# A change to a kernel

A Trainium2 kernel in raw Bass. Each change is traced through the code before it is run; then its result is given, and at the end why.

## The inputs

From the reference program:

~~~python
D_MODEL = 2048
BATCH = 1
SEQ = 128
DEPTH = 1
DEC_BATCH = 1
DEC_SEQ = 128
PAST_LEN = 128
GRID_W = 64
GLA_W = D_MODEL // 2
CONV_W = D_MODEL - GLA_W
GLA_HEADS = 4
DV_HEAD = GLA_W // GLA_HEADS
DK_HEAD = DV_HEAD // 2
GLA_DK = GLA_HEADS * DK_HEAD
GATE_RANK = 16
GATE_TAU = 16.0
CHUNK = 64
CONV_K = 31
N_EXPERTS = 16
N_GROUPS = 4
EXPERTS_PER_GROUP = N_EXPERTS // N_GROUPS
TOP_K = 2
MOE_FF = D_MODEL // 2
EXPERT_BLOCK = 128
DEEPNORM_ALPHA = (2 * DEPTH) ** 0.25
DEEPNORM_BETA = (8 * DEPTH) ** -0.25
EPS = 1e-5
V_START = 2 * GLA_DK
V_END = V_START + GLA_W
SPLIT_POINTS = (GLA_DK, 2 * GLA_DK, V_END, V_END + GLA_W, V_END + GLA_W + GATE_RANK, V_END + GLA_W + 2 * GATE_RANK)
IN_COLS = SPLIT_POINTS[-1] + 2 * CONV_W
kernel_name = 'hybrid_gla_conformer_moe_diffusion_step'
~~~

The reference program's inputs, by name, type and shape:

~~~text
x_prompt: float32 [1, 128, 2048]
x_sample: float32 [1, 128, 2048]
state_gla: float32 [1, 1, 2, 4, 128, 256]
c: float32 [1, 2048]
c_ctx: float32 [2048]
w_mod: float32 [1, 2048, 12288]
b_mod: float32 [1, 12288]
w_in: float32 [1, 2048, 5152]
w_gate_up: float32 [1, 2, 16, 512]
b_gate: float32 [1, 2, 512]
gla_norm_g: float32 [1, 1024]
w_dw: float32 [1, 31, 1024]
b_dw: float32 [1, 1024]
conv_ln_g: float32 [1, 1024]
conv_ln_b: float32 [1, 1024]
w_out: float32 [1, 2048, 2048]
ln1_g: float32 [1, 2048]
ln1_b: float32 [1, 2048]
ln2_g: float32 [1, 2048]
ln2_b: float32 [1, 2048]
w_router: float32 [2048, 16]
b_router: float32 [16]
w_e_gate: float32 [1, 16, 2048, 1024]
w_e_up: float32 [1, 16, 2048, 1024]
w_e_down: float32 [1, 16, 1024, 2048]
~~~

## The kernel

This version passes the check below. Parts that the changes do not touch are left out, as marked.

~~~python
from contextlib import ExitStack
import concourse.bass as bass
from concourse import mybir
ALU = mybir.AluOpType
ACT = mybir.ActivationFunctionType
F32 = mybir.dt.float32
I32 = mybir.dt.int32
U32 = mybir.dt.uint32
AX = mybir.AxisListType
P = 128
G = 2
D = 2048
KT = D // P
BANK = 512
NQ = D // BANK
HEADS, DK, DV = 4, 128, 256
# ... lines 17 to 30 left out
SLOTS = 8
DEEP = 12
UNIT = 2048
SEG_UNITS = KT
PASS_UNITS = 8
PASSES_IN = 5
PASS_COL = (4128, 3104, 0, 1024, 2048)
# ... lines 38 to 47 stand in the diff
C_SUM = C_SEL + 8 * P
C_KEY = C_SUM + 2
# ... lines 50 to 53 left out
def hybrid_step(nc, x_prompt, x_sample, state_gla, c, c_ctx, w_mod, b_mod, w_in, w_gate_up, b_gate,
# ... lines 55 to 57 left out
    with ExitStack() as ctx:
# ... lines 59 to 61 left out
        def sem(name):
            return ctx.enter_context(nc.semaphore(name))
        ps = [ctx.enter_context(nc.psum_tensor(f"bank{i}", [P, BANK], F32)) for i in range(8)]
        ring = sb("ring", [P, SLOTS, UNIT])
        xres = sb("xres", [P, G, D])
        hT = sb("hT", [P, KT, G * P])
        arena = sb("arena", [P, 5 * 2048])
        work = sb("work", [P, 10720])
# ... lines 70 to 78 left out
        rt = sb("rt", [P, 14, 32])
        extra = sb("extra", [P, 4, NE * MAX_EXTRA])
        steps = sb("steps", [P, 5, NSTEP + 1], I32)
        def part(t, at, *dims):
            n = 1
            for d in dims:
                n *= d
            v = t[:, at:at + n]
            if len(dims) == 2:
                return v.rearrange("p (a b) -> p a b", a=dims[0])
            if len(dims) == 3:
                return v.rearrange("p (a b c) -> p a b c", a=dims[0], b=dims[1])
            return v
        modrow = part(late, 0, 4, BANK)
        lnrow = part(late, UNIT, 2, BANK)
        condT = part(late, UNIT + 1024, KT, 32)
# ... lines 95 to 105 left out
        wgu = part(arena, 5120, 2, BANK)
        taprow = part(arena, 4096, 1024)
        posb = part(arena, 6144, D)
        rows = arena[0:88, 8192:8192 + P]
        h2 = part(arena, 0, G, D)
        g2b = part(arena, 4096, G, D)
        g1b = part(arena, 4096, G, D)
        yf = part(arena, 8192, D)
        kTt = part(work, 0, 2, HEADS, P)
        kdec = part(work, 1024, 2, BANK)
        attnT = part(work, 2048, 2, HEADS, P)
        qTt = part(work, 3072, 2, HEADS, P)
        smid = part(work, 4096, 2, HEADS, DV)
        sig = part(work, 4096, G, 1024)
        s0 = part(work, 6144, 2, HEADS, DV)
# ... lines 121 to 127 stand in the diff
        XT = part(work, 0, KT, CAP)
        hs = part(work, 2048, 2, BANK)
        hh = part(work, 3072, 2, BANK)
        lng = part(work, 4096, D)
        lnb = part(work, 6144, D)
        junk = part(work, 8192, BANK)
        hT8 = part(work, 8192, FT, P)
        hTs = part(work, 8192, 4, 2 * ONE)
        places = part(work, 9216, 4 * P)
        place3 = part(work, 10560, P)
        hTs3 = part(work, 8704, 4, 2 * ONE)
        wselT3 = part(arena, 9728, G, P)
# ... lines 140 to 147 left out
        before = const[:, C_BEFORE:C_BEFORE + P]
# ... lines 149 to 158 left out
        slot = [sem(f"slot{i}") for i in range(DEEP)]
        used = sem("weights_used")
        s_zero = sem("zeroed")
        s_const, s_rows, s_tap, s_wz, s_wgu, s_s0, s_wr, s_bmod, s_ln, s_lnb, s_ln2 = [
            sem(n) for n in ("const_in", "rows_in", "taps_in", "wz_in", "wgu_in", "s0_in", "router_in",
                             "bmod_in", "ln1_in", "ln1_bcast_in", "ln2_bcast_in")]
        s_sum = sem("sum_columns_in")
        s_cond, s_ident, cond_ps = [sem(n) for n in ("cond_in", "ident_in", "cond_ps")]
        s_x = [sem("x_prompt_in"), sem("x_sample_in")]
        silu_c = sem("cond_silu")
        rows_ps, tap_ps, cond_rdy, tap_rdy, xpos = [sem(n) for n in (
            "rows_ps", "tap_ps", "cond_ready", "tap_ready", "pos_added")]
        xT_ps, xT_ev, part_ev, col_ps, bcol_rdy, col_rdy, h_dve, h_act = [sem(n) for n in (
# ... lines 172 to 177 stand in the diff
        uT_ps, uT_ev, conv_c, back_ps, back_var, back_sd, back_ev = [sem(n) for n in (
            "uT_ps", "uT_evacuated", "conv_chain", "conv_back_ps", "conv_var", "conv_sd", "conv_normed")]
        a_ps, a_exp, a_rdy, at_ps, at_ev, kv_ps, kv_ev, kv2_ps, o_ps, o_sq, o_rdy = [sem(n) for n in (
            "decays_ps", "decays_exp", "qk_decayed", "attn_ps", "attn_masked", "kv_ps", "state_mid", "kv2_ps",
            "o_ps", "o_rms", "o_ready")]
        fin_rdy, state_out = sem("final_state_ready"), sem("state_out")
        yT_ps, yT_ev, cT_ps, cT_ev = [sem(n) for n in ("yT_ps", "yT_evacuated", "cT_ps", "cT_evacuated")]
        g1_in, mod2_in, row2, g1_row, mod2_row = [sem(n) for n in (
            "g1_broadcast", "ln1_mod_broadcast", "ln1_mod_rows", "g1_rows_kept", "ln1_mod_rows_kept")]
        m_ev, half_out, ln_v, ln_s, xn_rdy, h2_rdy, h2T_ps, h2T_v, h2T_s, lg_ps = [sem(n) for n in (
            "m_evacuated", "out_proj_prompt", "ln1_var", "ln1_sd", "x_normed", "h2_ready", "h2T_ps", "h2T_dve", "h2T_act", "logits_ps")]
        lmax, lexp, sel_rdy, rk_ps, tab_rdy = [sem(n) for n in (
            "logit_max", "logit_exp", "selected", "rank_ps", "steps_ready")]
        dch, ach = sem("dve_chain"), sem("act_chain")
        st_sel, st_gath, st_wTp, st_wN, st_xv, st_cmb, st_add = [sem(n) for n in (
            "step_selected", "step_gather_ps", "step_wT_ps", "step_wT", "step_x", "step_combine_ps", "step_added")]
        bk_a, bk_v, bk_hTp, bk_hT, bk_y = [sem(n) for n in (
            "block_gate", "block_up", "block_hT_ps", "block_hT", "block_y")]
        places_rdy, g2_row, g2_in = [sem(n) for n in ("places_ready", "g2_rows_kept", "g2_broadcast")]
        x1_rdy, added, t_var, t_sd, out_s = [sem(n) for n in (
            "x1_ready", "all_steps_added", "tail_var", "tail_sd", "out_done")]
        t_out = [sem("y_prompt_ready"), sem("y_sample_ready")]
        pch = sem("pool_chain")
        wmod2, win2, wout2 = w_mod[0], w_in[0], w_out[0]
# ... lines 202 to 208 stand in the diff
            eng.wait_ge(tab_rdy, 1)
# ... lines 210 to 222 left out
        block = ctx.enter_context(nc.Block())
# ... lines 224 to 238 stand in the diff
                        unit(ring[:, n % SLOTS, :].rearrange("p (i n) -> p i n", i=4),
                             wmod2[u * 512:(u + 1) * 512, s * D + qb * BANK:s * D + (qb + 1) * BANK]
                             .rearrange("(i p) n -> p i n", i=4))
            def wide_pass(w, col, us=range(PASS_UNITS), seg=None, kt0=0):
                for i, u in enumerate(us):
                    unit(ring[:, n % SLOTS, :].rearrange("p (i n) -> p i n", i=2),
# ... lines 245 to 248 left out
            for qb in range(1, NQ):
# ... lines 250 to 258 left out
            def expert(t, e, first=False):
                for i in range(STEP_UNITS):
                    sl = i % DEEP
                    r = i // 2
                    if i < 16:
                        w = w_e_gate if i % 2 == 0 else w_e_up
                        src = w[0, e, r * 256:(r + 1) * 256, :].rearrange("(i p) n -> p i n", i=2)
                        dst = buffer(sl).rearrange("p (i n) -> p i n", i=2)
                    else:
# ... lines 268 to 280 stand in the diff
            sp.wait_ge(tab_rdy, 2)
            with sp.Fori(0, MAX_EXTRA) as j:
                go = sp.value_load(steps[0:1, 3, bass.ds(j + NE, 1)], min_val=0, max_val=1)
                eo = sp.value_load(steps[0:1, 0, bass.ds(j + NE, 1)], min_val=0, max_val=NE - 1)
                with sp.If(go > 0):
# ... lines 286 to 292 stand in the diff
                for d in range(2):
# ... lines 294 to 305 stand in the diff
            pool.wait_ge(tab_rdy, 2)
            for g in range(G):
                nc.gpsimd.tensor_tensor(xres[:, g, :], xres[:, g, :], lng, ALU.mult).then_inc(pch, 1)
            for g in range(G):
                pool.wait_ge(pch, g + 1)
                nc.gpsimd.tensor_tensor(xres[:, g, :], xres[:, g, :], lnb, ALU.add).then_inc(x1_rdy, 1)
# ... lines 312 to 315 left out
        def _(act):
            n = 0
            def link(ins):
                nonlocal n
                n += 1
                ins.then_inc(ach, 1)
                act.wait_ge(ach, n)
# ... lines 323 to 332 left out
            act.dma_start(rows[56:88, :], r128(b_mod[0, 0:2 * D])).then_inc(s_rows, 16)
# ... lines 334 to 337 left out
            for kt in range(KT):
                q, j = divmod(kt, NQ)
                act.wait_ge(col_rdy, q + 1)
                nc.scalar.activation(hT[:, kt, P:2 * P], hT[:, kt, P:2 * P], ACT.Identity,
                                     bias=modcol[:, 0, q, j, 1:2], scale=modcol[:, 1, q, j, 1:2]).then_inc(h_act, 1)
            act.dma_start(wz, win2[:, Z_COL:Z_COL + 32].rearrange("(k p) n -> p k n", p=P)).then_inc(s_wz, 16)
            act.dma_start(const[:, P:C_SEL], table[:, P:C_SEL]).then_inc(s_const, 16)
# ... lines 345 to 351 stand in the diff
            for i, w in enumerate((ln1_g, ln1_b)):
                for g in range(G):
                    act.dma_start(lnrow[g:97 + g:32, i, :], w[0].rearrange("(q j) -> q j", q=NQ)).then_inc(s_ln, 16)
            for d in range(2):
                act.dma_start(wgu[RANK * d:RANK * d + RANK, d, :], w_gate_up[0, d]).then_inc(s_wgu, 16)
            act.dma_start(wgu[2 * RANK:2 * RANK + 1, :, :], b_gate).then_inc(s_wgu, 16)
            def evac(p, dst, func):
                act.wait_ge(used, pass_end(p))
                for g in range(G):
                    for hf in range(2):
                        nc.scalar.activation(dst[:, g, hf * BANK:(hf + 1) * BANK],
# ... lines 363 to 369 left out
            def gates(g, banks):
                if g == 0:
                    act.wait_ge(gate_rdy, 2)
                for d in range(2):
                    dst = gg[:, g, d, :]
                    act.wait_ge(gate_ps, 2 * (1 - g) + d + 1)
                    nc.scalar.activation(grelu[:, d, :], ps[banks[d]][:, :], ACT.Relu, scale=-1.0).then_inc(gate_out, 1)
                    link(nc.scalar.activation(dst, ps[banks[d]][:, :], ACT.Abs))
                    link(nc.scalar.activation(dst, dst, ACT.Exp, scale=-1.0))
# ... lines 379 to 396 stand in the diff
                for g in range(G):
                    act.dma_start(scratch[place, g].rearrange("(q j) -> q j", q=NQ),
                                  modrow[g:97 + g:32, place, :]).then_inc(signal, 16)
# ... lines 400 to 413 stand in the diff
                                         ACT.Exp).then_inc(a_exp, 1)
# ... lines 415 to 460 left out
            for g in range(G):
                nc.scalar.activation(rt[:, 1, g * NE:(g + 1) * NE], rt[:, 0, g * NE:(g + 1) * NE], ACT.Exp,
# ... lines 463 to 467 left out
            for g in range(G):
                for q in range(NQ):
                    act.dma_start(g2q[32 * q:32 * q + 32, g, :],
                                  scratch[3, g, q * BANK:(q + 1) * BANK].partition_broadcast(32)).then_inc(g2_in, 16)
            act.wait_ge(x1_rdy, 2)
            act.dma_start(lng, ln2_g[0].partition_broadcast(P)).then_inc(s_ln2, 16)
            act.dma_start(lnb, ln2_b[0].partition_broadcast(P)).then_inc(s_ln2, 16)
            def up_done(t):
                act.wait_ge(used, t * STEP_UNITS + (PRE_UNITS + 16))
            def down_done(t):
                act.wait_ge(used, t * STEP_UNITS + (PRE_UNITS + 24))
            def one(t):
                up_done(t)
                nc.scalar.copy(hs[:, 0, :], ps[0][:, :]).then_inc(bk_a, 1)
                act.wait_ge(bk_hTp, t * 3 + 1)
# ... lines 483 to 517 left out
        def _(pe):
            n = 0
            mm = nc.tensor.matmul
            tr = nc.tensor.transpose
            def arrive():
                pe.wait_ge(slot[n % SLOTS], 16 * (n // SLOTS + 1))
# ... lines 524 to 526 left out
            def seg_units(bank, kts):
                nonlocal n
                for kt in kts:
                    arrive()
                    for q in range(NQ):
                        last = mm(ps[bank][seg_slice(q), :], condT[:, kt, :],
# ... lines 533 to 538 stand in the diff
                    if qb:
                        pe.wait_ge(part_ev, 2 * qb - 1 + s)
                    elif s:
                        x_transposed(0)
                    for u in range(4):
                        arrive()
                        for i in range(4):
                            last = mm(ps[4 + s][seg_slice(i), :], condT[:, 4 * u + i, :],
                                      ring[:, n % SLOTS, i * BANK:(i + 1) * BANK], start=(u == 0), stop=(u == 3))
                        last.then_inc(used, 1)
                        n += 1
            def x_transposed(g):
# ... lines 551 to 554 left out
                for b in range(4):
                    if g:
                        pe.wait_ge(xT_ev, b + 1)
                    for i in range(4):
                        kt = 4 * b + i
# ... lines 560 to 571 left out
            def wide_pass(bank, us=range(PASS_UNITS), before=None, after=None):
                nonlocal n
                for u in us:
                    arrive()
                    for i in range(2):
                        kt = 2 * u + i
# ... lines 578 to 584 left out
                    last.then_inc(used, 1)
# ... lines 586 to 612 left out
            pe.wait_ge(col_rdy, NQ)
# ... lines 614 to 616 left out
            def gates(g, banks):
                for d in range(2):
                    mm(ps[banks[d]][:, :], zT[:, g * P:(g + 1) * P], wgu[:, d, :], start=True, stop=True).then_inc(gate_ps, 1)
# ... lines 620 to 629 left out
            for p in range(1, PASSES_IN):
                def free_bank(k):
# ... lines 632 to 639 left out
                    if p == 3 and k == 0:
# ... lines 641 to 655 stand in the diff
                        pe.wait_ge(s_wgu, 48)
# ... lines 657 to 664 stand in the diff
                        else:
                            pe.wait_ge(back_ev, 1)
                        for cc in range(CC):
                            last = tr(ps[BACK_BANKS[g][cc // 4]][:, (cc % 4) * P:(cc % 4 + 1) * P], convacc[:, cc, g, :], ident)
# ... lines 669 to 673 left out
            def segment_part(k):
                seg_units(0, range((0, 3, 6, 9, 12)[k], (3, 6, 9, 12, 16)[k]))
            def decays(gi, g):
# ... lines 677 to 683 stand in the diff
                for d in range(2):
                    for h in range(HEADS):
                        last = mm(ps[2 + d][:, h * P:(h + 1) * P], gg[:, g, d, h * P:(h + 1) * P], incl[d],
                                  start=True, stop=True)
                    last.then_inc(a_ps, 1)
                for d in range(2):
                    mm(ps[4 + d][:, :], rest[d], gg[:, g, d, :], start=True, stop=True).then_inc(a_ps, 1)
                for i in range(2):
                    for h in range(HEADS):
                        last = tr(ps[6 + i][:, h * P:(h + 1) * P], qk[:, g, i * 512 + h * P:i * 512 + (h + 1) * P], ident)
                    last.then_inc(a_ps, 1)
# ... lines 695 to 710 left out
            def outputs(gi, g):
# ... lines 712 to 715 left out
                for h in range(HEADS):
# ... lines 717 to 722 left out
                    mm(o, attnT[:, 1, h, :], v, start=False, stop=False)
                    for i, (d, ch, st) in enumerate(parts):
                        r = slice(HALF * ch, HALF * ch + HALF)
                        last = mm(o[r, :], qTt[:, d, h, r], st[:, d, h, :], start=False,
# ... lines 727 to 729 left out
            def conv_transposed(i):
# ... lines 731 to 733 left out
                for k in range(4):
# ... lines 735 to 742 stand in the diff
            segment_part(1)
# ... lines 744 to 749 left out
            decays(1, 0)
# ... lines 751 to 757 left out
            for i in range(G * 8):
                g, kt = divmod(i, 8)
# ... lines 760 to 764 left out
            def h2_transposed(g):
                pe.wait_ge(h2_rdy, g + 1)
                for b in range(4):
                    if g:
                        pe.wait_ge((h2T_v, h2T_s)[b % 2], b // 2 + 1)
                    for i in range(4):
                        kt = 4 * b + i
# ... lines 772 to 782 left out
            for g in range(G):
                for u in range(PASS_UNITS):
                    at = (n + u) % SLOTS
                    pe.wait_ge(slot[at], 16 * ((n + u) // SLOTS + 1))
                    for i in range(2):
                        kt = 2 * u + i
# ... lines 789 to 794 left out
                    if g == 1:
                        last.then_inc(used, 1)
# ... lines 797 to 814 left out
            def unit_in(t, i):
                sl = i % DEEP
                pe.wait_ge(slot[sl], t * 32 + 16 * ((PRE_UNITS // SLOTS if sl < SLOTS else 0) + i // DEEP + 1))
# ... lines 818 to 824 left out
            def up(t, *parts, rest=False):
                pe.wait_ge(st_xv, t * 4 + 4)
                for i in range(16):
# ... lines 828 to 841 left out
                    for c0, rows, place in parts:
                        for k in range(2):
                            kt = 2 * (i // 2) + k
# ... lines 845 to 849 left out
                    last.then_inc(used, 1)
                pe.wait_ge(st_sel, t + 2)
            def down(t, *parts):
                pe.wait_ge(bk_hT, t * 2 + 2)
                for i in range(FT):
# ... lines 855 to 861 left out
                    last.then_inc(used, 1)
# ... lines 863 to 871 left out
            def one(t):
# ... lines 873 to 877 left out
                for j in range(G * NQ):
# ... lines 879 to 886 left out
                    mm(ps[j][:, :], wselT[r, g, :], yf[r, g * BANK:(g + 1) * BANK], start=True, stop=True).then_inc(st_cmb, 1)
# ... lines 888 to 903 left out
            def three(t):
# ... lines 905 to 917 left out
                for j in range(G * NQ):
# ... lines 919 to 922 left out
                    mm(ps[j][:, :], wselT3[r, g, :], yf[r, 2 * BANK:3 * BANK], start=False, stop=True).then_inc(st_cmb, 1)
            def four(t):
# ... lines 925 to 936 left out
                for j in range(G * NQ):
                    g, q = divmod(j, NQ)
                    mm(ps[j][:, :], wselT[:, g, :], yf[:, q * BANK:(q + 1) * BANK], start=True, stop=True).then_inc(st_cmb, 1)
# ... lines 940 to 947 left out
        def _(dve):
            n = 0
            v = nc.vector
            def link(ins):
                nonlocal n
                n += 1
                ins.then_inc(dch, 1)
                dve.wait_ge(dch, n)
            link(v.memset(small[:, 63:64], EPS))
            dve.wait_ge(s_zero, 1)
# ... lines 958 to 960 left out
            def part_out(qb, s):
                dve.wait_ge(used, (10 * qb - 2 if qb else 0) + 4 * (s + 1))
# ... lines 963 to 967 left out
            def x_out(g):
                if g:
                    dve.wait_ge(s_x[1], 32)
                    v.tensor_tensor(xres[:, 1, :], xres[:, 1, :], posb, ALU.add).then_inc(xpos, 1)
# ... lines 972 to 982 left out
            v.tensor_scalar(bcol[:, 1], ps[6][:, 72:88].rearrange("p (a c) -> p a c", a=NQ),
                            1.0, None, ALU.add).then_inc(bcol_rdy, 1)
            dve.wait_ge(bcol_rdy, 1)
            dve.wait_ge(xT_ev, 8)
            for qb in range(NQ):
# ... lines 988 to 990 left out
                v.tensor_tensor(modcol[:, :, qb], ps[6][:, 0:16].rearrange("p (s j c) -> p s j c", s=2, j=NQ),
                                bcol[:, :, qb].unsqueeze(3).broadcast_to([P, 2, NQ, G]), ALU.add).then_inc(col_rdy, 1)
                dve.wait_ge(col_rdy, qb + 1)
                for j in range(NQ):
# ... lines 995 to 1000 stand in the diff
            dve.wait_ge(xpos, 1)
            for i in range(4):
                g, hf = divmod(i, 2)
# ... lines 1004 to 1009 stand in the diff
                v.tensor_copy(uT[:, 4 * (i % 2):4 * (i % 2) + 4, g, PAD:PAD + P],
                              ps[U_BANKS[i]][:, :].rearrange("p (c t) -> p c t", c=4)).then_inc(uT_ev, 1)
            dve.wait_ge(uT_ev, 4)
            done = 0
            for c0 in range(0, CC, 2):
                for k in range(TAPS):
                    for cc in (c0, c0 + 1):
                        src = uT[:, cc, :, k:k + P]
                        if k == 0:
                            last = v.tensor_scalar(convacc[:, cc], src, tapT[:, cc, 0:1], tapT[:, cc, TAPS:TAPS + 1],
                                                   ALU.mult, ALU.add)
                        else:
                            dve.wait_ge(conv_c, done - 1)
                            last = v.scalar_tensor_tensor(convacc[:, cc], src, tapT[:, cc, k:k + 1], convacc[:, cc],
# ... lines 1024 to 1029 stand in the diff
                    link(v.bn_stats(stats[:, g, b, :], ps[BACK_BANKS[g][b]][:, :]))
                v.bn_aggr(small[:, 50 + 2 * g:52 + 2 * g], stats[:, g, 0:2, :]).then_inc(back_var, 1)
                dve.wait_ge(back_sd, g + 1)
                link(v.reciprocal(small[:, 34 + g:35 + g], small[:, 32 + g:33 + g]))
                for b in range(2):
                    last = v.tensor_scalar(cn[:, g, b * BANK:(b + 1) * BANK], ps[BACK_BANKS[g][b]][:, :],
# ... lines 1036 to 1038 left out
            def gla(gi, g):
                for d in range(2):
# ... lines 1041 to 1048 left out
                    dve.wait_ge(a_ps, 6 * gi + 6)
                    v.tensor_tensor(kTt[:, d], ps[7][:, :].rearrange("p (h t) -> p h t", h=HEADS), kTt[:, d],
# ... lines 1051 to 1056 stand in the diff
                                      ps[2 + d][:, :].rearrange("p (h t) -> p h t", h=HEADS)).then_inc(at_ev, 1)
                if g == 1:
                    dve.wait_ge(s_s0, 16)
                    dve.wait_ge(cT_ps, 4)
                    for i in range(8):
                        d, h = divmod(i, HEADS)
                        dve.wait_ge(kv_ps, i // 2 + 1)
                        v.scalar_tensor_tensor(smid[:, d, h, :], s0[:, d, h, :], decay[:, d, d, h:h + 1],
                                               ps[4 + i // 2][:, (i % 2) * DV:(i % 2 + 1) * DV],
                                               ALU.mult, ALU.add).then_inc(kv_ev, 1)
                else:
                    dve.wait_ge(kv_ev, 12)
                    for i in range(8):
                        d, h = divmod(i, HEADS)
                        dve.wait_ge(kv2_ps, i // 2 + 1)
                        v.scalar_tensor_tensor(s0[:, d, h, :], smid[:, d, h, :], decay[:, d, 1 - d, h:h + 1],
                                               ps[4 + i // 2][:, (i % 2) * DV:(i % 2 + 1) * DV],
                                               ALU.mult, ALU.add).then_inc(fin_rdy, 1)
# ... lines 1075 to 1080 left out
            def segment_in(s, bank, units):
                dve.wait_ge(used, units)
                v.tensor_tensor(modrow[:, s - 2, :], ps[bank][:, :], modrow[:, s - 2, :], ALU.add).then_inc(seg_dve, 1)
            dve.wait_ge(ev[4], 4)
            gla(0, 1)
            dve.wait_ge(s_bmod, 32)
            segment_in(4, 0, pass_end(4) + 1 + SEG_UNITS)
            gla(1, 0)
            for i in range(4):
                g, b = divmod(i, 2)
                dve.wait_ge(yT_ps, i + 1)
                v.tensor_tensor(hT[:, 4 * b:4 * b + 4, g * P:(g + 1) * P],
                                ps[2 + i][:, :].rearrange("p (k t) -> p k t", k=4),
# ... lines 1094 to 1100 stand in the diff
            dve.wait_ge(g1_in, 32)
            def evacuate(p, g):
                nonlocal n
                for hf in range(2):
# ... lines 1105 to 1107 left out
                    ins.then_inc(m_ev, 1)
                    dve.wait_ge(m_ev, 4 * p + 2 * g + hf + 1)
# ... lines 1110 to 1123 stand in the diff
                dve.wait_ge(ln_s, g + 1)
                link(v.reciprocal(small[:, 42 + g:43 + g], small[:, 40 + g:41 + g]))
# ... lines 1126 to 1129 left out
                v.scalar_tensor_tensor(h2[:, g, :], h2[:, g, :], small[:, 42 + g:43 + g], B2b[:, g, :],
                                       ALU.mult, ALU.add).then_inc(h2_rdy, 1)
# ... lines 1132 to 1144 left out
            v.tensor_scalar(places[:, 3 * P:4 * P], iota, float(CAP), None, ALU.add).then_inc(places_rdy, 1)
# ... lines 1146 to 1209 left out
            v.tensor_scalar(steps[:, 1, 0:NE], rt[:, 10, 0:NE], 1.0, None, ALU.add).then_inc(tab_rdy, 1)
# ... lines 1211 to 1239 left out
            def add(t):
                for j in range(8):
# ... lines 1242 to 1244 left out
                    v.tensor_tensor(xres[:, g, cs], ps[j][:, :], xres[:, g, cs], ALU.add).then_inc(st_add, 1)
            gained = [hs[:, 0, :], hs[:, 1, :], hh[:, 0, :], hh[:, 1, :]]
            def gain_add(t):
                dve.wait_ge(pch, 2 * G)
                dve.wait_ge(g2_in, 16 * (G + G * NQ))
                for j in range(9):
# ... lines 1251 to 1255 left out
                    if j:
                        g, q = divmod(j - 1, 4)
                        cs = slice(q * BANK, (q + 1) * BANK)
                        dve.wait_ge(st_add, t * 8 + (8 + j))
# ... lines 1260 to 1266 stand in the diff
                dve.wait_ge(bk_a, t * 3 + 3)
                v.tensor_tensor(hTs, hs[:, 1, 0:256].rearrange("p (c s) -> p c s", c=4),
# ... lines 1269 to 1275 stand in the diff
                add(t)
            def two(t):
# ... lines 1278 to 1280 left out
                gathered(t + 1, 0)
# ... lines 1282 to 1288 stand in the diff
                e = dve.value_load(steps[0:1, 0, bass.ds(t, 1)], min_val=0, max_val=NE - 1)
                weigh(wsel3, e, place3).then_inc(bk_v, 1)
                dve.wait_ge(st_wTp, t + 1)
                v.tensor_copy(wselT3, ps[4][:, 256:512].rearrange("p (g t) -> p g t", g=G))
                weights_next(t)
                dve.wait_ge(bk_a, t * 3 + 1)
                v.tensor_tensor(hh[:, 0, :], hs[:, 0, :], ps[1][:, :], ALU.mult).then_inc(bk_v, 1)
                dve.wait_ge(used, t * STEP_UNITS + (PRE_UNITS + 16))
                v.tensor_copy(hh[:, 1, :], ps[3][:, :]).then_inc(bk_v, 1)
                gathered(t + 1, 0)
                dve.wait_ge(bk_hTp, t * 3 + 1)
                v.tensor_copy(hT8[:, 0:4, :], ps[0][:, :].rearrange("p (c s) -> p c s", c=4)).then_inc(bk_hT, 1)
                dve.wait_ge(bk_hTp, t * 3 + 3)
                dve.wait_ge(bk_a, t * 3 + 3)
                v.tensor_tensor(hTs3, hs[:, 1, 0:256].rearrange("p (c s) -> p c s", c=4),
                                ps[3][:, 0:256].rearrange("p (c s) -> p c s", c=4), ALU.mult).then_inc(bk_hT, 1)
                gathered(t + 1, 1)
                dve.wait_ge(used, t * STEP_UNITS + (PRE_UNITS + 24))
                v.tensor_copy(yf[:, BANK:2 * BANK], ps[1][:, :]).then_inc(bk_y, 2)
                gain_add(t)
            def four(t):
                weights_next(t)
# ... lines 1311 to 1314 left out
                for hf in range(2):
                    dve.wait_ge(bk_hTp, t * 3 + 2 * hf + 1)
# ... lines 1317 to 1323 stand in the diff
            dve.wait_ge(places_rdy, 1)
            dve.wait_ge(tab_rdy, 1)
# ... lines 1326 to 1332 stand in the diff
            v.memset(small[:, 62:63], 0.0).then_inc(added, 1)
            dve.wait_ge(added, 1)
            for g in range(G):
                for q in range(NQ):
# ... lines 1337 to 1339 left out
            for g in range(G):
                dve.wait_ge(t_sd, g + 1)
                link(v.reciprocal(small[:, 42 + g:43 + g], small[:, 40 + g:41 + g]))
                for hf in range(2):
                    cs = slice(hf * D // 2, (hf + 1) * D // 2)
                    link(v.scalar_tensor_tensor(xres[:, g, cs], xres[:, g, cs], small[:, 36 + 2 * g:37 + 2 * g], lng[:, cs],
                                                ALU.subtract, ALU.mult))
                    v.scalar_tensor_tensor(xres[:, g, cs], xres[:, g, cs], small[:, 42 + g:43 + g], lnb[:, cs],
                                           ALU.mult, ALU.add).then_inc(t_out[g], 1)
# ... lines 1349 to 1381 left out
def kernel(**inputs):
# ... lines 1383 to 1389 left out
    for name, a in [(n, inputs[n]) for n in _INS] + [("table", table), ("pos", pos)]:
        a = _np.ascontiguousarray(a)
        arrays[f"in_{name}_dram"] = a
        args.append(nc.dram_tensor(f"in_{name}_dram", a.shape, _mybir.dt.from_np(a.dtype), kind="ExternalInput").ap())
    for i, (shape, dtype) in enumerate(_OUTS):
        dt = _mybir.dt.from_np(_np.dtype(dtype))
        args.append(nc.dram_tensor(f"out_{i}_dram", shape, dt, kind="ExternalOutput").ap())
# ... lines 1397 to 1399 left out
~~~

## The check

Each version is built for the chip and then run in the instruction-level simulator with its race detector on. The run must end, and the outputs must be finite and agree with the reference within bounds. A version can fail by a data race, a semaphore race, a deadlock, NaN or inf, wrong values, a read of memory that it has not written, or a refusal by the build. The simulator fills memory that was never written with NaN and refuses most reads of bytes that still belong to an earlier tile.

## Change 1, to the kernel above

~~~diff
--- before.py
+++ after.py
@@ -38,10 +38,12 @@
 Z_COL = 3072
 GATE_BANKS = {1: (1, 2), 0: (2, 3)}
 U_BANKS = (5, 6, 0, 5)
-BACK_BANKS = ((6, 0), (1, 6))
+BACK_BANKS = ((6, 0), (1, 0))
+SUM_BANK = 4
 H2T_BANKS = (0, 1, 2, 5)
 STEP_UNITS = 24
 PRE_UNITS = 6 * SEG_UNITS + (PASSES_IN + 2) * PASS_UNITS
+PE_UNITS = PRE_UNITS - SEG_UNITS
 MAX_EXTRA = G * P * 2 // (CAP + 1)
 NSTEP = NE + MAX_EXTRA
 C_ID, C_INCF, C_RESTF, C_INCB, C_RESTB, C_BEFORE, C_ONES, C_IOTA, C_SEL = [P * i for i in range(9)]
@@ -121,7 +123,8 @@
         UW = P + 2 * PAD
         uT = part(work, 8192, CC, G, UW)
         modpart = part(work, 0, 2, BANK)
-        grelu = part(work, 0, 2, BANK)
+        grelu = part(arena, 4096, 2, BANK)
+        segacc = part(work, 0, G, D)
         segrow = part(work, 3072, BANK)
         G2b = part(work, 0, G, D)
         B2b = part(work, 4096, G, D)
@@ -172,6 +175,7 @@
             "xT_ps", "xT_evacuated", "modpart_evacuated", "modcol_ps", "bcol_ready", "modcol_ready",
             "h1_prompt", "h1_sample")]
         seg_out, seg_add, seg_dve = [sem(n) for n in ("seg_out", "seg_added", "seg_evacuated")]
+        g1_acc, g1_ps, g1_add, col_one = [sem(n) for n in ("g1_products", "g1_sum_ps", "g1_added", "one_columns")]
         z_ps, z_ev, gate_ps, gate_out, gate_rdy = [sem(n) for n in (
             "z_ps", "z_evacuated", "gate_ps", "gate_out", "gate_ready")]
         ev = [sem(f"pass{i}_evacuated") for i in range(PASSES_IN)]
@@ -202,7 +206,7 @@
         def pass_bank(p, i):
             return (4 * p + i) % 7
         def pass_end(p):
-            return 2 * SEG_UNITS + PASS_UNITS + 2 * PASS_UNITS * p - (1 if p else 0)
+            return 2 * SEG_UNITS + PASS_UNITS * (1 + p) + max(0, PASS_UNITS * (p - 2) - 1)
         def seg_slice(q):
             return slice(32 * q, 32 * q + 32)
         def for_steps(eng, one, two, three, four):
@@ -224,15 +228,20 @@
         @block.sync
         def _(sp):
             n = 0
-            def unit(dst, src):
+            by_pe, by_dve = [], []
+            def unit(dst, src, dve_unit=False):
                 nonlocal n
                 if n >= SLOTS:
-                    sp.wait_ge(used, n - SLOTS + 1)
+                    if n - SLOTS in by_dve:
+                        sp.wait_ge(g1_acc, G * (by_dve.index(n - SLOTS) + 1))
+                    else:
+                        sp.wait_ge(used, by_pe.index(n - SLOTS) + 1)
+                (by_dve if dve_unit else by_pe).append(n)
                 sp.dma_start(dst, src).then_inc(slot[n % SLOTS], 16)
                 n += 1
             def segment(s, kts=range(KT)):
                 for kt in kts:
-                    unit(ring[:, n % SLOTS, :], wmod2[kt * P:(kt + 1) * P, s * D:(s + 1) * D])
+                    unit(ring[:, n % SLOTS, :], wmod2[kt * P:(kt + 1) * P, s * D:(s + 1) * D], s == 2)
             def first_mod(qb):
                 for s in range(2):
                     for u in range(4):
@@ -268,13 +277,13 @@
                         src = w_e_down[0, e, (i - 16) * P:(i - 15) * P, :]
                         dst = buffer(sl)
                     if first and i < SLOTS:
-                        sp.wait_ge(used, PRE_UNITS + i - SLOTS + 1)
+                        sp.wait_ge(used, PE_UNITS + i - SLOTS + 1)
                     elif first and i == SLOTS:
                         sp.wait_ge(lg_ps, 2)
                     elif first and i == SLOTS + 2:
                         sp.wait_ge(g2_row, 32)
                     elif not first or i >= DEEP:
-                        sp.wait_ge(used, t * STEP_UNITS + (PRE_UNITS + i - DEEP + 1))
+                        sp.wait_ge(used, t * STEP_UNITS + (PE_UNITS + i - DEEP + 1))
                     sp.dma_start(dst, src).then_inc(slot[sl], 16)
             for t in range(NE):
                 expert(t, t % NGRP * PER + t // NGRP, t == 0)
@@ -286,7 +295,7 @@
                     expert(j + NE, eo)
         @block.gpsimd
         def _(pool):
-            for t in (condT[:, :, :], modrow[:, :, :], lnrow[:, :, :], wgu, attnT, uT):
+            for t in (condT[:, :, :], modrow[:, :, :], lnrow[:, :, :], wgu, uT):
                 nc.gpsimd.memset(t, 0.0).then_inc(s_zero, 1)
             nc.gpsimd.memset(zT, 1.0).then_inc(s_zero, 1)
             def gates(g):
@@ -294,12 +303,13 @@
                     pool.wait_ge(gate_out, 4 * (1 - g) + 2 * d + 2)
                     nc.gpsimd.tensor_tensor(gg[:, g, d, :], gg[:, g, d, :], grelu[:, d, :], ALU.add).then_inc(gate_rdy, 1)
             def add_segment(s):
-                pool.wait_ge(seg_out, s - 1)
+                pool.wait_ge(seg_out, 1)
                 nc.gpsimd.tensor_tensor(modrow[:, s - 2, :], modrow[:, s - 2, :], segrow, ALU.add).then_inc(seg_add, 1)
             gates(1)
             pool.wait_ge(s_bmod, 32)
-            add_segment(2)
             gates(0)
+            pool.wait_ge(g1_ps, 1)
+            nc.gpsimd.memset(attnT, 0.0).then_inc(s_zero, 1)
             add_segment(3)
             pool.wait_ge(xn_rdy, 2)
             pool.wait_ge(s_lnb, 32)
@@ -345,7 +355,7 @@
             act.dma_start(const[:, C_SUM + 2:C_END], table[:, C_SUM + 2:C_END]).then_inc(s_const, 16)
             act.dma_start(taprow[0:TAPS, :], w_dw[0]).then_inc(s_tap, 16)
             act.dma_start(taprow[TAPS:TAPS + 1, :], b_dw).then_inc(s_tap, 16)
-            act.wait_ge(s_zero, 7)
+            act.wait_ge(s_zero, 6)
             mod_rows = b_mod[0].rearrange("(s q j) -> q s j", q=NQ, j=BANK)
             for g in range(G):
                 act.dma_start(modrow[g:97 + g:32, :, :], mod_rows[:, 2:6, :]).then_inc(s_bmod, 16)
@@ -379,18 +389,16 @@
                     nc.scalar.activation(dst, dst, ACT.Ln, bias=ones[:, 0:1]).then_inc(gate_out, 1)
             def segment_out(s):
                 act.wait_ge(used, pass_end(2 * s - 2) + 1)
-                if s == 3:
-                    act.wait_ge(seg_add, 1)
                 nc.scalar.copy(segrow, ps[7][:, :]).then_inc(seg_out, 1)
             gates(1, GATE_BANKS[1])
             evac(2, qk, ACT.Copy)
-            segment_out(2)
             gates(0, GATE_BANKS[0])
             evac(3, vv, ACT.Copy)
             for g in range(G):
                 act.wait_ge(back_var, g + 1)
                 nc.scalar.activation(small[:, 32 + g:33 + g], small[:, 51 + 2 * g:52 + 2 * g], ACT.Sqrt,
                                      bias=small[:, 63:64]).then_inc(back_sd, 1)
+            act.wait_ge(gate_rdy, 4)
             evac(4, rs, ACT.Silu)
             segment_out(3)
             def keep(place, signal):
@@ -400,14 +408,14 @@
             def broadcast(dst, place, signal):
                 for g in range(G):
                     act.dma_start(dst[:, g, :], scratch[place, g].partition_broadcast(P)).then_inc(signal, 16)
-            act.wait_ge(seg_add, 1)
+            act.wait_ge(g1_add, 1)
             keep(0, g1_row)
             for gi, g in enumerate((1, 0)):
                 if gi:
                     act.wait_ge(o_ps, 2)
                 else:
                     act.wait_ge(gate_rdy, 4)
-                    act.wait_ge(seg_add, 2)
+                    act.wait_ge(seg_add, 1)
                 for d in range(2):
                     act.wait_ge(a_ps, 6 * gi + 1 + d)
                     nc.scalar.activation(qTt[:, d], ps[2 + d][:, :].rearrange("p (h t) -> p h t", h=HEADS),
@@ -533,6 +541,9 @@
                                   ring[:, n % SLOTS, q * BANK:(q + 1) * BANK], start=(kt == 0), stop=(kt == KT - 1))
                     last.then_inc(used, 1)
                     n += 1
+            def skip_unit():
+                nonlocal n
+                n += 1
             def first_mod(qb):
                 nonlocal n
                 for s in range(2):
@@ -641,15 +652,26 @@
                         pe.wait_ge(uT_ev, 4)
                     if p == 4 and k == 0:
                         pe.wait_ge(gate_out, 8)
+                    if p == 4 and k == 2:
+                        pe.wait_ge(g1_add, 1)
                     if k == 3:
                         pe.wait_ge(ev[p - 1], 1)
                 def after(u):
                     s = 2 + (p - 1) // 2
-                    if u == 0 and p == 1:
+                    if u == 0 and p == 3:
                         pe.wait_ge(tap_rdy, 2)
-                    if u == 0 and p == 3:
-                        pe.wait_ge(seg_out, 1)
-                    seg_units(7, [8 * ((p - 1) % 2) + u])
+                    if p >= 3:
+                        seg_units(7, [8 * (p - 3) + u])
+                    else:
+                        skip_unit()
+                    if p == 3 and u == 4:
+                        pe.wait_ge(g1_acc, G * SEG_UNITS)
+                        pe.wait_ge(col_one, 1)
+                        for g in range(G):
+                            for q in range(NQ):
+                                last = mm(ps[SUM_BANK][seg_slice(q), :], rt[:, g, :], segacc[:, g, q * BANK:(q + 1) * BANK],
+                                          start=(g == 0), stop=(g == 1))
+                        last.then_inc(g1_ps, 1)
                     if p == 1 and u == 2:
                         pe.wait_ge(ev[0], 4)
                         pe.wait_ge(z_ev, 1)
@@ -657,8 +679,8 @@
                         gates(1, GATE_BANKS[1])
                     if p == 2 and u == 1:
                         u_transposed()
-                    if p == 4 and u in (1, 4):
-                        g = (u - 1) // 3
+                    if p == 4 and u in (4, 7):
+                        g = (u - 4) // 3
                         if g == 0:
                             pe.wait_ge(ev[3], 4)
                             pe.wait_ge(conv_c, TAPS * CC)
@@ -677,7 +699,7 @@
                 if gi == 0:
                     pe.wait_ge(gate_rdy, 4)
                     pe.wait_ge(ev[4], 4)
-                    pe.wait_ge(seg_out, 2)
+                    pe.wait_ge(seg_out, 1)
                 else:
                     pe.wait_ge(o_rdy, 4)
                     pe.wait_ge(kv_ev, 8)
@@ -735,8 +757,8 @@
                     cc = 4 * (i % 2) + k
                     last = tr(ps[1][:, k * P:(k + 1) * P], cn[:, g, cc * P:(cc + 1) * P], ident)
                 last.then_inc(cT_ps, 1)
+            decays(0, 1)
             pe.wait_ge(back_ev, 2)
-            decays(0, 1)
             conv_transposed(0)
             segment_part(0)
             conv_transposed(1)
@@ -995,6 +1017,26 @@
                     kt = NQ * qb + j
                     v.tensor_scalar(hT[:, kt, 0:P], hT[:, kt, 0:P], modcol[:, 1, qb, j, 0:1], modcol[:, 0, qb, j, 0:1],
                                     ALU.mult, ALU.add).then_inc(h_dve, 1)
+            link(v.memset(rt[:, 0:2, :], 0.0))
+            link(v.memset(rt[:, 0, 0:1], 1.0))
+            v.memset(rt[:, 1, 1:2], 1.0).then_inc(col_one, 1)
+            made = 0
+            def seg_product(kt):
+                nonlocal made
+                unit = 2 * SEG_UNITS + PASS_UNITS + 2 * kt + 1
+                dve.wait_ge(slot[unit % SLOTS], 16 * (unit // SLOTS + 1))
+                w = ring[:, unit % SLOTS, :]
+                for g in range(G):
+                    if kt == 0:
+                        last = v.tensor_scalar(segacc[:, g, :], w, condT[:, kt, g:g + 1], None, ALU.mult)
+                    else:
+                        dve.wait_ge(g1_acc, made - 1)
+                        last = v.scalar_tensor_tensor(segacc[:, g, :], w, condT[:, kt, g:g + 1], segacc[:, g, :],
+                                                      ALU.mult, ALU.add)
+                    last.then_inc(g1_acc, 1)
+                    made += 1
+            for kt in range(8):
+                seg_product(kt)
             dve.wait_ge(tap_ps, 1)
             v.tensor_copy(tapT[:, :, :], ps[7][:, 0:256].rearrange("p (c k) -> p c k", c=CC)).then_inc(tap_rdy, 1)
             dve.wait_ge(used, pass_end(1))
@@ -1004,6 +1046,8 @@
                 dve.wait_ge(ev[0], i + 1)
                 cs = slice(hf * BANK, (hf + 1) * BANK)
                 v.tensor_tensor(uu[:, g, cs], ps[pass_bank(1, i)][:, :], sig[:, g, cs], ALU.mult).then_inc(ev[1], 1)
+            seg_product(8)
+            seg_product(9)
             for i in range(4):
                 g = i // 2
                 dve.wait_ge(uT_ps, i + 1)
@@ -1024,6 +1068,12 @@
                                                           ALU.mult, ALU.add)
                         last.then_inc(conv_c, 1)
                         done += 1
+                        if done % 6 == 0 and done <= 36:
+                            seg_product(9 + done // 6)
+                        if done == 180:
+                            dve.wait_ge(s_bmod, 32)
+                            dve.wait_ge(g1_ps, 1)
+                            v.tensor_tensor(modrow[:, 0, :], ps[SUM_BANK][:, :], modrow[:, 0, :], ALU.add).then_inc(g1_add, 1)
             for g in range(G):
                 dve.wait_ge(back_ps, g + 1)
                 for b in range(2):
@@ -1051,6 +1101,7 @@
                                     ALU.mult).then_inc(a_rdy, 1)
                     dve.wait_ge(a_exp, 6 * gi + 3 * d + 3)
                     v.tensor_tensor(kdec[:, d, :], qk[:, g, 512:1024], kdec[:, d, :], ALU.mult).then_inc(a_rdy, 2)
+                dve.wait_ge(s_zero, 7)
                 for d in range(2):
                     dve.wait_ge(at_ps, 2 * gi + d + 1)
                     v.copy_predicated(attnT[:, d], incl[d].bitcast(U32).unsqueeze(1).broadcast_to([P, HEADS, P]),
@@ -1094,7 +1145,7 @@
                                 gcol[:, 0, 4 * b:4 * b + 4].unsqueeze(2).broadcast_to([P, 4, P]), ALU.mult).then_inc(yT_ev, 1)
             dve.wait_ge(s_ln, 64)
             dve.wait_ge(seg_dve, 1)
-            dve.wait_ge(seg_add, 2)
+            dve.wait_ge(seg_add, 1)
             link(v.scalar_tensor_tensor(lnrow[:, 1, :], modrow[:, 2, :], 1.0, lnrow[:, 1, :], ALU.add, ALU.mult))
             link(v.scalar_tensor_tensor(modrow[:, 2, :], modrow[:, 2, :], 1.0, lnrow[:, 0, :], ALU.add, ALU.mult))
             v.tensor_tensor(modrow[:, 1, :], modrow[:, 1, :], lnrow[:, 1, :], ALU.add).then_inc(row2, 1)
@@ -1110,14 +1161,14 @@
                     link(v.scalar_tensor_tensor(xres[:, g, cs], xres[:, g, cs], ALPHA, g1b[:, g, cs], ALU.mult, ALU.add))
                     v.bn_stats(stats[:, g, q, :], xres[:, g, cs]).then_inc(dch, 1)
                     n += 1
-            dve.wait_ge(used, PRE_UNITS - SEG_UNITS - PASS_UNITS)
+            dve.wait_ge(used, PE_UNITS - SEG_UNITS - PASS_UNITS)
             evacuate(0, 0)
             evacuate(0, 1)
             for g in range(G):
                 if g == 0:
                     dve.wait_ge(half_out, 1)
                 else:
-                    dve.wait_ge(used, PRE_UNITS - SEG_UNITS)
+                    dve.wait_ge(used, PE_UNITS - SEG_UNITS)
                 evacuate(1, g)
                 dve.wait_ge(dch, n)
                 v.bn_aggr(small[:, 36 + 2 * g:38 + 2 * g], stats[:, g, :, :]).then_inc(ln_v, 1)
@@ -1260,7 +1311,7 @@
                         v.tensor_tensor(xres[:, g, cs], gained[(j - 1) % 4], xres[:, g, cs], ALU.add)
             def one(t):
                 weights_next(t)
-                dve.wait_ge(used, t * STEP_UNITS + (PRE_UNITS + 16))
+                dve.wait_ge(used, t * STEP_UNITS + (PE_UNITS + 16))
                 v.tensor_copy(hh[:, 0, :], ps[1][:, :]).then_inc(bk_v, 3)
                 gathered(t + 1, 0)
                 dve.wait_ge(bk_hTp, t * 3 + 3)
@@ -1269,7 +1320,7 @@
                                 ps[3][:, 0:256].rearrange("p (c s) -> p c s", c=4), ALU.mult).then_inc(bk_hT, 2)
                 gathered(t + 1, 1)
                 dve.wait_ge(g2_in, 16 * (G + G * NQ))
-                dve.wait_ge(used, t * STEP_UNITS + (PRE_UNITS + 24))
+                dve.wait_ge(used, t * STEP_UNITS + (PE_UNITS + 24))
                 for g in range(G):
                     v.tensor_tensor(yf[:, g * BANK:(g + 1) * BANK], ps[3][:, :], g2q[:, g, :], ALU.mult).then_inc(bk_y, 2)
                 dve.wait_ge(pch, 2 * G)
@@ -1282,7 +1333,7 @@
                 dve.wait_ge(bk_hTp, t * 3 + 3)
                 v.tensor_copy(hT8[:, 0:4, :], ps[2][:, :].rearrange("p (c s) -> p c s", c=4)).then_inc(bk_hT, 2)
                 gathered(t + 1, 1)
-                dve.wait_ge(used, t * STEP_UNITS + (PRE_UNITS + 24))
+                dve.wait_ge(used, t * STEP_UNITS + (PE_UNITS + 24))
                 v.tensor_copy(yf[:, BANK:2 * BANK], ps[3][:, :]).then_inc(bk_y, 2)
                 gain_add(t)
             def three(t):
@@ -1317,7 +1368,7 @@
                     v.tensor_copy(hT8[:, 4 * hf:4 * hf + 4, :],
                                   ps[hf][:, :].rearrange("p (c s) -> p c s", c=4)).then_inc(bk_hT, 1)
                 gathered(t + 1, 1)
-                dve.wait_ge(used, t * STEP_UNITS + (PRE_UNITS + 24))
+                dve.wait_ge(used, t * STEP_UNITS + (PE_UNITS + 24))
                 for q in range(2, 4):
                     v.tensor_copy(yf[:, q * BANK:(q + 1) * BANK], ps[2 + q][:, :]).then_inc(bk_y, 1)
                 gain_add(t)
@@ -1326,7 +1377,7 @@
             select_next(0)
             gathered(0, 0)
             gathered(0, 1)
-            segment_in(5, 3, PRE_UNITS)
+            segment_in(5, 3, PE_UNITS)
             v.memset(small[:, 62:63], 0.0).then_inc(st_add, 8)
             extra_steps()
             for_steps(dve, one, two, three, four)
~~~

### Trace

1. Hunks in diff order.
 - Constants: `BACK_BANKS` for g=1 becomes (1,0); `SUM_BANK = 4` is new; `PE_UNITS = PRE_UNITS - SEG_UNITS`.
 - Buffers: `grelu` moves to arena 4096..5119; `segacc` takes work 0..4095.
 - Semaphores `g1_acc`, `g1_ps`, `g1_add`, `col_one` are new; `pass_end` is rewritten.
 - SP: `unit` tracks PE and VectorE consumers; expert waits go to `PE_UNITS`.
 - Pool: attnT memset moves late; `add_segment(2)` is dropped.
 - ScalarE: `s_zero` 6, `segment_out(2)` removed, `gate_rdy` 4 before pass 4, `g1_add` before `keep(0)`, `seg_add` counts fall.
 - PE: `skip_unit`, the summing matmuls, tap wait and back transposes moved, `decays(0, 1)` moved above the `back_ev` wait.
 - VectorE: ones columns, `seg_product`, addition at `done == 180`, `s_zero` 7, several `used` targets moved to `PE_UNITS`.

2. Unit totals. PRE_UNITS = 6·16 + 7·8 = 152, so PE_UNITS = 136. The 16 units of segment 2 are passed over by `skip_unit`, which raises `n` but gives no `used`. At the end of the prologue `n` is 152 and `used` is 136. Slot arithmetic still follows `n`, so `unit_in` keeping `PRE_UNITS // SLOTS` = 19 is right, while every wait on `used` must count from 136.

3. `pass_end`: p=0 gives 32+8 = 40. Passes 1 and 2 give only wide-unit increments: 48 and 56. Pass 3 interleaves 8 wide and 8 segment units, its last wide unit being number 15: 56+15 = 71, and the formula gives 32+32+7 = 71. Pass 4 gives 72+15 = 87, and the formula gives 32+40+15 = 87. `pass_end(4) + 1 + SEG_UNITS` is 104 for segment 4. These agree.

4. Do VectorE's unit numbers match? `unit = 2·16 + 8 + 2·kt + 1` = 41 + 2kt: 41 at kt 0, 55 at kt 7, 71 at kt 15. Pass 1 holds 40..55 and pass 2 56..71, with segment units on odd places. Unit 41 uses slot 1, wait 16·6 = 96. Consistent with `skip_unit` after each wide unit.

5. Can the prologue lock up? PE calls `u_transposed` at p=2, u=1, after unit 58; `uu` is made only after products 0..7, the last of which needs unit 55. SP loads 55 once 47 (VectorE kt 3) is done, and 54 once PE has taken 46. Both lie behind. Products 8 and 9 need units 57 and 59; unit 58 needs 50 from PE, unit 59 needs 51 from VectorE. Products 10..15 sit at `done` 6..36, ending at unit 71, which needs 63 (kt 11) and, through 70, PE's 62. PE's sum at p=3, u=4 waits for `g1_acc` 32, exactly 2·16. Its wait on `g1_add` at p=4, k=2 is met by VectorE at `done == 180`, with `g1_ps` already given. No cycle there.

6. Accumulation chain: `dve.wait_ge(g1_acc, made - 1)`. For kt=1, g=0, `made` is 2 and the wait is 1, which is the write of segacc g=0. For kt=15, g=1, `made` is 31, the wait is 30, and the earlier writer of g=1 was number 30. On the Vector engine a same-engine read after a write needs such a semaphore wait or an explicit drain; the Trainium skill says that the engine's own DRAIN after each op does not make it safe. It has the wait.

7. Sum matmul: `rt[:, g, :]` is [128,32], giving 32 output partitions at 32q in bank 4, with column g alone being one. Row g of each quadrant receives the partition sum for that g, the other rows zero, and start at g=0, stop at g=1 accumulate within each quadrant. One bank holds 512 fp32. `col_one` guards the columns. Pass 4 has bank (16+2)%7 = 4 at k=2, guarded by `g1_add`. Whether bank 4 was emptied from pass 2 beforehand rests partly on left-out lines.

8. Overlays: attnT lies within segacc, and Pool's memset follows `g1_ps`, so PE has read segacc by then. `copy_predicated` waits for `s_zero` 7. `segrow` is written by ScalarE after `used` 88, behind the sum in PE order, since matmuls complete in program order. These hold.

9. Now every wait on `used` that starts from PRE_UNITS. SP's two, VectorE's in `one`, `two`, `four`, the evacuations and `segment_in(5, 3, ...)` were changed. Which printed lines were not? ScalarE has `act.wait_ge(used, t * STEP_UNITS + (PRE_UNITS + 16))` in `up_done` and `(PRE_UNITS + 24)` in `down_done`. VectorE's `three` keeps both `(PRE_UNITS + 16)` and `(PRE_UNITS + 24)`. No hunk touches them.

10. Is a late target harmless? Run step t=0 of kind `one`. PE's `up` consumes 16 units, so `used` reaches 136+16 = 152. ScalarE's `up_done(0)` wants 152+16 = 168. That takes 16 more units: 8 of `down(0)` and 8 of step 1's `up`.
 `down(0)` opens with `pe.wait_ge(bk_hT, t * 2 + 2)`, that is 2. In VectorE's `one`, the increment of 2 is on the `hTs` multiply, placed after `dve.wait_ge(bk_a, t * 3 + 3)`. ScalarE's first `bk_a` increment is the copy `hs[:, 0, :]`, directly after `up_done(t)`. Thus ScalarE waits for `used` 168, PE stays at 152 waiting for `bk_hT`, and VectorE waits for `bk_a`. A closed cycle.

11. Could another path escape? For a step of kind `three`, VectorE itself waits for 168 before `hh[:, 1, :]` and the `bk_hT` increments that follow in its order, while PE needs `bk_hT` 2 to go past 152. It also stops. ScalarE's bodies for the other kinds are left out. Experts average 512/16 = 32 tokens, and `ONE` works out at 32 from the 256-column `hs` view as [4, 2·ONE], so kind `one` is expected among the 16 steps. Even at a later t the same gap of 16 units remains.

12. Ranking: the prologue shows no fault in the printed lines, and the expert loop stops on any schedule at its first step of kind `one` or `three`. The forecast is a hang, with ScalarE waiting on a `used` count that still includes the skipped units.

Verdict before the run: it deadlocks (chance of passing: 4 in 100).

### Result

The version deadlocked.

~~~text
DeadlockException: Deadlock detected!
simulate(): machine quiescent with 22 timeline(s) still parked — deadlock:
  Core 0: ACT waits for PE, PE waits for ACT.
  The program has branches, so an instruction said to be still to come may never run.
  Core 0: ACT is stuck at I-1635 (TensorCopy, kernel.py:489): weights_used (Sem112) is 152 and must be >= 168. PE I-3173 (Matmult, kernel.py:869) adds 1 on each pass of its loop, and PE is stuck in that loop at I-3288; 95 more instructions would add to it.
  Core 0: PE is stuck at I-3288 (Matmult, kernel.py:888): block_gate (Sem215) is 0 and must be >= 1. ACT I-1635 (TensorCopy, kernel.py:489) would add 1, but ACT is stuck at it; 7 more instructions would add to it.
  Core 0: DVE is stuck at I-5407 (EventSemaphore, just before kernel.py:1319): block_hT_ps (Sem217) is 0 and must be >= 3. PE I-3291 (Matmult, kernel.py:888) would add 1, but comes 3 instructions after I-3288, where PE is stuck; 7 more instructions
~~~

## Trying a fix

Steps 9 and 10 found it: ACT needs weights_used 168 = 152 + 16, has 152 = 136 + 16. PE already stops at block_gate, before step 10's `bk_hT`; DVE, whose entry is cut, awaits block_hT_ps. `up_done`, `down_done` and both waits in `three` need `PE_UNITS`; `unit_in` counts loads.

~~~diff
--- before.py
+++ after.py
@@ -482,7 +482,7 @@
             act.dma_start(lnb, ln2_b[0].partition_broadcast(P)).then_inc(s_ln2, 16)
             def up_done(t):
-                act.wait_ge(used, t * STEP_UNITS + (PRE_UNITS + 16))
+                act.wait_ge(used, t * STEP_UNITS + (PE_UNITS + 16))
             def down_done(t):
-                act.wait_ge(used, t * STEP_UNITS + (PRE_UNITS + 24))
+                act.wait_ge(used, t * STEP_UNITS + (PE_UNITS + 24))
             def one(t):
                 up_done(t)
@@ -1345,5 +1345,5 @@
                 dve.wait_ge(bk_a, t * 3 + 1)
                 v.tensor_tensor(hh[:, 0, :], hs[:, 0, :], ps[1][:, :], ALU.mult).then_inc(bk_v, 1)
-                dve.wait_ge(used, t * STEP_UNITS + (PRE_UNITS + 16))
+                dve.wait_ge(used, t * STEP_UNITS + (PE_UNITS + 16))
                 v.tensor_copy(hh[:, 1, :], ps[3][:, :]).then_inc(bk_v, 1)
                 gathered(t + 1, 0)
@@ -1355,5 +1355,5 @@
                                 ps[3][:, 0:256].rearrange("p (c s) -> p c s", c=4), ALU.mult).then_inc(bk_hT, 1)
                 gathered(t + 1, 1)
-                dve.wait_ge(used, t * STEP_UNITS + (PRE_UNITS + 24))
+                dve.wait_ge(used, t * STEP_UNITS + (PE_UNITS + 24))
                 v.tensor_copy(yf[:, BANK:2 * BANK], ps[1][:, :]).then_inc(bk_y, 2)
                 gain_add(t)
~~~

At step 0 `up_done` now asks for 152, which the message shows reached, and `down_done` for 160, the end of that step's `down`. Each later step adds 24, as PE does. The four waits regain their old places relative to PE's work, so no new race is expected. What remains is a left-out wait still based on `PRE_UNITS`, or wrong values from the new sum that the hang hid; both look unlikely. Chance of passing: 87 in 100.

The patched version passed the check.

The pass confirms that the loop ends and the outputs agree once the four waits count from `PE_UNITS`; the patched version was not run on a chip. The patch cures the fault, adds no order beyond the intended one and gives up no part of the change. The two waits in `three` were patched in the same run as ScalarE's, so neither is proven alone. The printed lines show no further place to mend.

## Why change 1 failed

The rule comes from the code: a wait must not exceed what its counter can reach before the waiter moves. Before the change every prologue unit added to `used`, so `PRE_UNITS` was the true base; `skip_unit()` took 16 of them away. A chip would hang too; the Trainium skill's page on debugging hangs names unsatisfiable semaphore waits as a cause.

The trace in hindsight. The trace's forecast was right, decided by steps 9 and 10. Step 10 names two waits wrongly: "PE stays at 152 waiting for `bk_hT`" is false, since PE stops earlier, at `bk_a` >= 1; "VectorE waits for `bk_a`" is false, since VectorE stops at `bk_hTp` >= 3, which `one` tests first. PE's `bk_a` wait stands in left-out lines. Step 11's stop in `three` was not seen, because the failing run stopped at step 0 in `one`. Step 7 left the freeing of bank 4 open because of left-out lines; the patched version keeps that code and ran without a race reported in the simulator.

To carry over. When a change takes units away from the engine that raises a shared counter, recount every wait on that counter in every engine's block, including helpers such as `up_done` that the diff does not touch.
